# A change to a kernel

A Trainium2 kernel in Tile for eight cores. Each change is traced through the code before it is run; then its result is given, and at the end why.

## The reference

~~~python
import jax, jax.numpy as jnp
from jax import lax
import numpy as np
D_MODEL = 1024
BATCH = 1
SEQ = 1024
DEPTH = 1
CHUNK = 64
Q_BLOCK = 128
SB_HEADS = 8
SB_HEAD_DIM = 64
SB_WIDTH = SB_HEADS * SB_HEAD_DIM
HG_HEADS = 4
HG_HEAD_DIM = 128
HG_WIDTH = HG_HEADS * HG_HEAD_DIM
N_BRANCH = 2
D_FF = 4 * D_MODEL
IN_COLS = 3 * SB_WIDTH + 4 * HG_WIDTH + N_BRANCH * D_MODEL
EPS = 1e-6
kernel_name = "hybrid_stickbreak_hgrn2_gated_merge"
def rmsnorm(x, g):
    xf = x.astype(jnp.float32)
    y = xf * lax.rsqrt(jnp.mean(xf * xf, axis=-1, keepdims=True) + EPS)
    return y * g.astype(jnp.float32)
def split_heads(t, n_heads):
    b, s, w = t.shape
    return t.reshape(b, s, n_heads, w // n_heads).transpose(0, 2, 1, 3)
def merge_heads(t):
    b, h, s, d = t.shape
    return t.transpose(0, 2, 1, 3).reshape(b, s, h * d)
def stick_breaking_attention(q, k, v):
    b, h, s, dh = q.shape
    nb = s // Q_BLOCK
    scale = dh ** -0.5
    qb = q.reshape(b, h, nb, Q_BLOCK, dh).transpose(2, 0, 1, 3, 4)
    kpos = jnp.arange(s)
    def block(args):
        qi, i = args
        qpos = i * Q_BLOCK + jnp.arange(Q_BLOCK)
        z = jnp.einsum('bhqd,bhkd->bhqk', qi, k) * scale
        mask = kpos[None, :] < qpos[:, None]
        log_beta = jax.nn.log_sigmoid(z)
        log_rem = jnp.where(mask, log_beta - z, 0.0)
        between = lax.cumsum(log_rem, axis=3, reverse=True) - log_rem
        w = jnp.where(mask, jnp.exp(log_beta + between), 0.0)
        return jnp.einsum('bhqk,bhkd->bhqd', w, v)
    out = lax.map(block, (qb, jnp.arange(nb)))
    return out.transpose(1, 2, 0, 3, 4).reshape(b, h, s, dh)
def hgrn2_chunkwise(q, k, v, log_f):
    b, h, s, dk = q.shape
    dv = v.shape[-1]
    nc = s // CHUNK
    def to_chunks(t):
        return t.reshape(b, h, nc, CHUNK, t.shape[-1]).transpose(2, 0, 1, 3, 4)
    qc, kc, vc, gc = to_chunks(q), to_chunks(k), to_chunks(v), to_chunks(log_f)
    causal = jnp.arange(CHUNK)[:, None] >= jnp.arange(CHUNK)[None, :]
    def step(state, inp):
        qi, ki, vi, gi = inp
        bcum = jnp.cumsum(gi, axis=2)
        diff = bcum[:, :, :, None, :] - bcum[:, :, None, :, :]
        decay = jnp.exp(jnp.where(causal[:, :, None], diff, -jnp.inf))
        scores = jnp.einsum('bhtd,bhsd,bhtsd->bhts', qi, ki, decay)
        o = jnp.einsum('bhts,bhse->bhte', scores, vi) \
            + jnp.einsum('bhtd,bhde->bhte', qi * jnp.exp(bcum), state)
        b_last = bcum[:, :, -1:, :]
        k_dec = ki * jnp.exp(b_last - bcum)
        state = jnp.exp(b_last[:, :, 0, :])[..., None] * state \
            + jnp.einsum('bhsd,bhse->bhde', k_dec, vi)
        return state, o
    s0 = jnp.zeros((b, h, dk, dv), jnp.float32)
    _, o = lax.scan(step, s0, (qc, kc, vc, gc))
    return o.transpose(1, 2, 0, 3, 4).reshape(b, h, s, dv)
def hybrid_layer(x, layer, norm1_g, w_in, b_gate, lb_logits, hg_norm_g, w_o_sb, w_o_hg, w_out,
                 norm2_g, w_ff1, w_ff2):
    f32 = jnp.float32
    xn = rmsnorm(x, norm1_g[layer])
    u = xn @ w_in[layer].astype(f32)
    c = np.cumsum([SB_WIDTH, SB_WIDTH, SB_WIDTH, HG_WIDTH, HG_WIDTH, HG_WIDTH, HG_WIDTH, D_MODEL])
    q_sb, k_sb, v_sb, f_raw, i_hg, q_hg, g_hg, gate_sb, gate_hg = jnp.split(u, list(c), axis=-1)
    o_sb = stick_breaking_attention(split_heads(q_sb, SB_HEADS), split_heads(k_sb, SB_HEADS),
                                    split_heads(v_sb, SB_HEADS))
    o_sb = merge_heads(o_sb)
    lb_all = jnp.cumsum(jax.nn.softmax(lb_logits.astype(f32), axis=0), axis=0)
    lb = lb_all[layer]
    sig = jax.nn.sigmoid(f_raw)
    f = lb + (1.0 - lb) * sig
    log_f = jnp.log(f)
    k_hg = (1.0 - lb) * jax.nn.sigmoid(-f_raw)
    o_hg = hgrn2_chunkwise(split_heads(jax.nn.silu(q_hg), HG_HEADS), split_heads(k_hg, HG_HEADS),
                           split_heads(i_hg, HG_HEADS), split_heads(log_f, HG_HEADS))
    o_hg = rmsnorm(o_hg, hg_norm_g[layer].reshape(HG_HEADS, 1, HG_HEAD_DIM))
    o_hg = merge_heads(o_hg) * jax.nn.silu(g_hg)
    bg = b_gate[layer].astype(f32)
    g_a = jax.nn.sigmoid(gate_sb + bg[:D_MODEL])
    g_b = jax.nn.sigmoid(gate_hg + bg[D_MODEL:])
    merged = g_a * (o_sb @ w_o_sb[layer].astype(f32)) + g_b * (o_hg @ w_o_hg[layer].astype(f32))
    h = x.astype(f32) + merged @ w_out[layer].astype(f32)
    hn = rmsnorm(h, norm2_g[layer])
    a = jnp.square(jax.nn.relu(hn @ w_ff1[layer].astype(f32)))
    h = h + a @ w_ff2[layer].astype(f32)
    return h
def setup_float32(seed: int = 0) -> dict:
    key = jax.random.key(0)
    ks = jax.random.split(key, 14)
    f32 = jnp.float32
    def nrm(k, shape, fan_in):
        return jax.random.normal(k, shape, f32) * (fan_in ** -0.5)
    return {
        "x": jax.random.normal(ks[0], (BATCH, SEQ, D_MODEL), f32),
        "norm1_g": 1.0 + 0.05 * jax.random.normal(ks[1], (DEPTH, D_MODEL), f32),
        "w_in": nrm(ks[2], (DEPTH, D_MODEL, IN_COLS), D_MODEL),
        "b_gate": 0.05 * jax.random.normal(ks[3], (DEPTH, N_BRANCH * D_MODEL), f32),
        "lb_logits": 0.5 * jax.random.normal(ks[4], (DEPTH + 1, HG_WIDTH), f32),
        "hg_norm_g": 1.0 + 0.05 * jax.random.normal(ks[5], (DEPTH, HG_WIDTH), f32),
        "w_o_sb": nrm(ks[6], (DEPTH, SB_WIDTH, D_MODEL), SB_WIDTH),
        "w_o_hg": nrm(ks[7], (DEPTH, HG_WIDTH, D_MODEL), HG_WIDTH),
        "w_out": nrm(ks[8], (DEPTH, D_MODEL, D_MODEL), D_MODEL),
        "norm2_g": 1.0 + 0.05 * jax.random.normal(ks[9], (DEPTH, D_MODEL), f32),
        "w_ff1": nrm(ks[10], (DEPTH, D_MODEL, D_FF), D_MODEL),
        "w_ff2": nrm(ks[11], (DEPTH, D_FF, D_MODEL), D_FF),
        "final_g": 1.0 + 0.05 * jax.random.normal(ks[12], (D_MODEL,), f32),
    }
def reference_float32(x, norm1_g, w_in, b_gate, lb_logits, hg_norm_g, w_o_sb, w_o_hg, w_out,
              norm2_g, w_ff1, w_ff2, final_g):
    h = x.astype(jnp.float32)
    for layer in range(DEPTH):
        h = hybrid_layer(h, layer, norm1_g, w_in, b_gate, lb_logits, hg_norm_g, w_o_sb, w_o_hg,
                         w_out, norm2_g, w_ff1, w_ff2)
    return rmsnorm(h, final_g).astype(x.dtype)
_drawn_inputs = setup_float32
def setup_float32(seed=0):
    import zlib
    import numpy as np
    out = dict(_drawn_inputs(seed))
    spreads = {}
    factors = {'b_gate': 6.422, 'lb_logits': 2.921, 'hg_norm_g': 3.533}
    for name, (base, spread) in spreads.items():
        noise = np.random.default_rng([zlib.crc32(name.encode()), seed]).standard_normal(out[name].shape)
        drawn = base * np.exp(spread * noise) if base else spread * noise
        out[name] = __import__('jax').numpy.asarray(drawn.astype(out[name].dtype))
    for name, factor in factors.items():
        out[name] = (out[name] * factor).astype(out[name].dtype)
    return out
def setup_inputs():
    return {k: jnp.asarray(v).astype(jnp.bfloat16) for k, v in setup_float32(0).items()}
def reference(**inputs):
    out = reference_float32(**{k: v.astype(jnp.float32) for k, v in inputs.items()})
    return jax.tree.map(lambda v: v.astype(jnp.bfloat16), out)
~~~

## The kernel

This version passes the check below. Parts that the changes do not touch are left out, as marked.

~~~python
from concourse import mybir
import concourse.bass as bass
from concourse.libnrt import get_dma_mask_from_physical, logical_to_physical_core_id
from concourse.replica_groups import CoreAddress
from concourse.masks import make_identity, make_upper_triangular, make_lower_triangular
BF = mybir.dt.bfloat16
F = mybir.dt.float32
AF = mybir.ActivationFunctionType
ALU = mybir.AluOpType
EPS = 1e-6
GROUPS = [list(range(8))]
NEG = -30000.0
CLAMP = 80.0
NW1 = 17
NW2 = 18
PRE = 8
MID = 14
XA = 640
BIG = 1.0e30
def input_shard_spec():
    return {"x": (None, ("core_a", "core_b", "hbm"), None)}
class Buf:
    def __init__(self, cls, make):
        self.cls, self.make, self.tile, self.users = cls, make, None, 0
    def get(self):
        if self.tile is None:
            self.tile = self.make()
        return self.tile
class Plan:
    ENGS = ("PE", "ACT", "DVE", "POOL", "NET")
    LAT = {"PE": 0.2, "ACT": 0.14, "DVE": 0.12, "POOL": 0.15, "NET": 0.0}
    def __init__(self, caps):
        self.ops, self.writer, self.caps = [], {}, dict(caps)
    def op(self, eng, dur, fn, reads=(), writes=(), bufs=(), hold=()):
        deps = {self.writer[n] for n in list(reads) + list(writes) if n in self.writer}
        i = len(self.ops)
        engs = (eng,) if isinstance(eng, str) else eng
        durs = dur if isinstance(dur, tuple) else (dur,) * len(engs)
        self.ops.append(dict(engs=engs, durs=durs, fn=fn, deps=deps, bufs=list(bufs)))
        for b in list(bufs) + list(hold):
            b.users += 1
        for n in writes:
            self.writer[n] = i
        return i
    def emit(self, order):
        assert sorted(i for i, _ in order) == list(range(len(self.ops)))
        done = set()
        for i, e in order:
            o = self.ops[i]
            assert o["deps"] <= done and self.ENGS[e] in o["engs"]
            done.add(i)
            if o["fn"] is not None:
                o["fn"](self.ENGS[e])
def kernel(tc, ins, outs):
    nc = tc.nc
    out = outs[0]
    x = ins["x"]
    w_in = ins["w_in"][0]
    pid = nc.partition_id()
    half = pid % 2
    hp = (pid // 2) * 2
    hd = pid // 2
    def sync_dep(later, earlier):
        tc.add_manual_dep(later.ins, earlier.ins.name, mybir.DependencyInfo(mybir.DependencyClass.Sync, mybir.DependencyReason.DATA), reason="pace")
    def order_dep(later, earlier):
        tc.add_manual_dep(later.ins, earlier.ins.name, mybir.DependencyInfo(mybir.DependencyClass.NoSync, mybir.DependencyReason.DATA), reason="order")
    import contextlib
    es = contextlib.ExitStack()
    per = es.enter_context(tc.sbuf_pool(name="per", bufs=1))
    psum = es.enter_context(tc.psum_pool(name="psum", bufs=1))
    def mm_bank(dt=F, n=512):
        return psum.tile([128, n], dt, tag="mm", bufs=2, name="mmb")
    def z_bank():
        return psum.tile([128, 512], F, tag="z", bufs=4, name="zb")
    W1 = per.tile([128, 8, 4096], BF, tag="W1", name="W1")
    WOS = per.tile([128, 4, 1024], BF, tag="WOS", name="WOS")
    WOH = per.tile([128, 4, 1024], BF, tag="WOH", name="WOH")
    WOUT = per.tile([128, 8, 1024], BF, name="WOUT")
    ident = per.tile([128, 128], BF, name="ident")
    ones = per.tile([128, 128], BF, name="ones")
    prmT = per.tile([128, 40], F, name="prmT")
    xT = per.tile([128, 8, 128], BF, name="xT")
    gT_all = per.tile([128, 8, 2, 128], BF, name="gT_all")
    oR = per.tile([128, 2, 4, 128], BF, name="oR")
    epst = per.tile([128, 1], F, name="epst")
    ph1 = tc.sbuf_pool(name="ph1", bufs=1)
    p1 = ph1.__enter__()
    apool = tc.sbuf_pool(name="att", bufs=1)
    ap = apool.__enter__()
    earlyA = tc.sbuf_pool(name="earlyA", bufs=1, side="right")
    pa = earlyA.__enter__()
    xnT = pa.tile([128, 8, 8, 128], BF, name="xnT")
    orecv = per.tile([128, 2, 8, 128], BF, name="orecv")
    st_all = per.tile([128, 8, 128], BF, name="st_all")
    ccm = tc.collective(replica_groups=GROUPS, shared_outs=[xnT[:], gT_all[:], orecv[:], st_all[:]], sems=8)
    cc = ccm.__enter__()
    nc.scalar.preload_act_table_set("natural_log_exp_and_others")
    whi = pa.tile([128, 8, 128], BF, name="whi")
    wsb = pa.tile([128, 8, 192], BF, name="wsb")
    wg = pa.tile([128, 8, 256], BF, name="wg")
    prm = pa.tile([24, 128], BF, name="prm")
    prm2 = pa.tile([16, 128], BF, name="prm2")
    wh = [pa.tile([128, 8, 128], BF, name="wh%d" % n) for n in range(3)] + [whi]
    earlyX = tc.sbuf_pool(name="earlyX", bufs=1, side="right")
    px = earlyX.__enter__()
    xo = px.tile([128, 1024], BF, name="xo")
    nc.sync.dma_start(out=xo[:, 0:XA], in_=x[0][:, 0:XA])
    nc.scalar.dma_start(out=xo[:, XA:1024], in_=x[0][:, XA:1024])
    nc.scalar.dma_start(out=WOS[:, 0, 0:512], in_=ins["w_o_sb"][0][0:128, 0:512])
    nc.scalar.dma_start(out=prm[0:8, :], in_=ins["norm1_g"][0].rearrange("(a b) -> a b", b=128))
    nc.scalar.dma_start(out=prm[8:16, :], in_=ins["norm2_g"][0].rearrange("(a b) -> a b", b=128))
    wv3 = w_in.rearrange("(c p) f -> p c f", p=128)
    def load_wh(n):
        off = (1536, 2560, 3072, 2048)[n]
        return nc.sync.dma_start(out=wh[n][:], in_=wv3[:, :, bass.ds(hd * 128 + off, 128)])
    def load_sb(n):
        return nc.sync.dma_start(out=wsb[:, :, n * 64:(n + 1) * 64], in_=wv3[:, :, bass.ds(pid * 64 + n * 512, 64)])
    for n in range(3):
        load_sb(n)
    load_wh(0)
    nc.vector.memset(prm2[:], 0.0)
    nc.sync.dma_start(out=prm2[0:2, :], in_=ins["lb_logits"][:, bass.ds(hd * 128, 128)])
    nc.sync.dma_start(out=prm2[2:4, :], in_=ins["b_gate"][0, bass.ds(pid * 256, 256)].rearrange("(a b) -> a b", b=128))
    nc.sync.dma_start(out=prm2[4:5, :], in_=ins["hg_norm_g"][0:1, bass.ds(hd * 128, 128)])
    nc.vector.memset(ones[:], 1.0)
    make_identity(nc, ident[:])
    nc.gpsimd.dma_start(out=prm[16:24, :], in_=ins["final_g"].rearrange("(a b) -> a b", b=128))
    nc.vector.memset(epst[:], EPS)
    wb = z_bank()
    def warm(n, after=None):
        for _ in range(n):
            m_ = nc.tensor.matmul(wb[:, 0:128], lhsT=ones[:], rhs=ones[:], start=True, stop=True, skip_group_check=True)
            if after is not None:
                order_dep(m_, after)
        return m_
    w_ = warm(26)
    pp = mm_bank(BF, 1024)
    order_dep(nc.tensor.transpose(pp[:, 0:24], prm[:], ident[0:24, 0:24]), w_)
    nc.scalar.copy(prmT[:, 0:24], pp[:, 0:24])
    g1T = prmT[:, 0:8]
    g2T = prmT[:, 8:16]
    xnm = px.tile([128, 8, 128], BF, name="xnm")
    ss = p1.tile([128, 2], F, name="ss")
    xnv = xnm[:].rearrange("p c f -> p (c f)")
    nc.scalar.activation(xnv[:, 0:XA], xo[:, 0:XA], AF.Square, accum_out=ss[:, 0:1])
    nc.vector.tensor_tensor_reduce(xnv[:, XA:1024], xo[:, XA:1024], xo[:, XA:1024], 1.0 / 1024, EPS, ALU.mult, ALU.add, ss[:, 1:2])
    rs = p1.tile([128, 1], F, name="rs")
    nc.scalar.activation(rs[:], ss[:, 0:1], AF.Ln, scale=1.0 / 1024, bias=ss[:, 1:2])
    nc.scalar.activation(rs[:], rs[:], AF.Exp, scale=-0.5)
    xn = px.tile([128, 1024], BF, name="xn")
    pts = [psum.tile([128, 1024], BF, tag="z", bufs=4, name="pt") for _ in range(2)]
    for n, (a, b) in enumerate(((0, 2), (2, 8))):
        nc.vector.tensor_scalar(xn[:, a * 128:b * 128], xo[:, a * 128:b * 128], rs[:], None, op0=ALU.mult)
        for c in range(a, b):
            t_ = nc.tensor.transpose(pts[n][:, c * 128:(c + 1) * 128], xn[:, c * 128:(c + 1) * 128], ident[:])
    for q in range(4):
        cs = slice(q * 2, q * 2 + 2)
        ev = nc.vector.tensor_tensor(xnm[:, cs, :], pts[min(q, 1)][:].rearrange("p (c f) -> p c f", f=128)[:, cs, :],
                                g1T[:, cs].unsqueeze(2).to_broadcast([128, 2, 128]), op=ALU.mult)
        inc = cc.remote_dma_broadcast_einops(xnT[:, cs, :, :], xnm[:, cs, :], remote_sem=cc.sems[q], repeat="R p c f -> S p c R f")
    pt2 = mm_bank(BF, 1024)
    for c in range(8):
        m_ = nc.tensor.transpose(pt2[:, c * 128:(c + 1) * 128], xo[:, c * 128:(c + 1) * 128], ident[:])
        order_dep(m_, t_)
    nc.scalar.copy(xT[:].rearrange("p c f -> p (c f)"), pt2[:])
    w_ = warm(24, m_)
    loads = [load_wh(1), load_wh(3), load_wh(2)]
    sync_dep(loads[0], ev)
    loads.append(nc.sync.dma_start(out=wg[:], in_=wv3[:, :, bass.ds(pid * 256 + 3584, 256)]))
    lbd = p1.tile([128, 1], F, name="lbd")
    for q in range(4):
        cc.wait_inc(cc.sems[q], inc, acquire=[xnT[:, q * 2:q * 2 + 2, :, :]])
    earlyX.__exit__(None, None, None)
    earlyB = tc.sbuf_pool(name="earlyB", bufs=1, side="right", reuse_waits="tile")
    wp = earlyB.__enter__()
    ut = p1.tile([128, 128], BF, name="ut")
    make_upper_triangular(nc, ut[:], val=1.0, diag=False)
    negtri = p1.tile([128, 128], BF, name="negtri")
    make_lower_triangular(nc, negtri[:], val=-1.0, diag=True)
    negm = p1.tile([128, 128], BF, name="negm")
    make_lower_triangular(nc, negm[:], val=NEG, diag=True)
    negones = p1.tile([128, 128], BF, name="negones")
    nc.vector.memset(negones[:], -1.0)
    mb = p1.tile([128, 128], BF, name="mb")
    nc.gpsimd.memset(mb[:], 1.0)
    mb3 = mb[:].rearrange("p (n w) -> p n w", w=8)
    nc.gpsimd.affine_select(out=mb3, in_=mb3, pattern=[[-8, 16], [0, 8]], compare_op=ALU.is_ge, fill=0.0, base=0, channel_multiplier=1)
    nc.gpsimd.affine_select(out=mb3, in_=mb3, pattern=[[8, 16], [1, 8]], compare_op=ALU.is_ge, fill=0.0, base=0, channel_multiplier=-1)
    m8 = p1.tile([128, 128], BF, name="m8")
    nc.gpsimd.memset(m8[:], 0.0)
    m83 = m8[:].rearrange("p (n w) -> p n w", w=16)
    nc.gpsimd.memset(m83[:, :, 8:16], 1.0)
    nc.gpsimd.affine_select(out=m83, in_=m83, pattern=[[-16, 8], [0, 16]], compare_op=ALU.is_ge, fill=0.0, base=0, channel_multiplier=1)
    nc.gpsimd.affine_select(out=m83, in_=m83, pattern=[[16, 8], [0, 16]], compare_op=ALU.is_ge, fill=0.0, base=7, channel_multiplier=-1)
    par = p1.tile([128, 8], F, name="par")
    nc.gpsimd.memset(par[:], 0.0)
    nc.gpsimd.memset(par[:].rearrange("p (a b) -> p a b", b=2)[:, :, 1:2], 1.0)
    flO = p1.tile([128, 1], F, name="flO")
    nc.vector.tensor_copy(flO[:], par[:, bass.ds(pid, 1)])
    flE = p1.tile([128, 1], F, name="flE")
    nc.vector.tensor_scalar(flE[:], flO[:], -1.0, 1.0, op0=ALU.mult, op1=ALU.add)
    def load(dst, src, depth=4):
        d = nc.sync.dma_start(out=dst, in_=src)
        sync_dep(d, loads[-depth])
        loads.append(d)
    def stream(dst, src, piece):
        n = dst.shape[1]
        for a in range(0, n, piece):
            load(dst[:, a:a + piece, :], src[a * 128:(a + piece) * 128, :].rearrange("(a p) f -> p a f", p=128))
    load(WOS[:, 0, 512:1024], ins["w_o_sb"][0][0:128, 512:1024])
    stream(WOS[:, 1:4], ins["w_o_sb"][0][128:512], 1)
    stream(WOH, ins["w_o_hg"][0], 1)
    stream(WOUT, ins["w_out"][0], 1)
    def load_w1(i):
        a, hh = divmod(i, 4)
        load(W1[:, a, hh * 1024:(hh + 1) * 1024], ins["w_ff1"][0, a * 128:(a + 1) * 128, hh * 1024:(hh + 1) * 1024])
    for i in range(NW1):
        load_w1(i)
    xnf = xnT[:].rearrange("p c a f -> p c (a f)")
    QT = p1.tile([128, 1024], BF, name="QT")
    KT = p1.tile([128, 1024], BF, name="KT")
    order_dep(nc.vector.memset(KT[64:128, :], 0.0), ev)
    xo_off = bass.ds(half * 4, 4)
    osend = p1.tile([128, 2, 8, 128], BF, name="osend")
    order_dep(nc.vector.memset(osend[:, 0], 0.0), ev)
    incs, exps, last_pv = {}, [None], [None]
    Sz = [[p1.tile([128, 512], BF, name="Sx%d%d" % (g, j)) for j in range(2)] for g in range(2)]
# ... lines 228 to 230 left out
    gsend = p1.tile([128, 2, 8, 128], BF, name="gsend")
    vp = p1.tile([128, 8, 128], BF, name="vp")
    kT = p1.tile([128, 512], BF, name="kT")
    qT = p1.tile([128, 512], BF, name="qT")
    ggT = p1.tile([128, 512], BF, name="ggT")
    iv = p1.tile([128, 4, 128], BF, name="iv")
    Bx = p1.tile([128, 513], F, name="Bx")
    nc.gpsimd.memset(Bx[:, 0:1], 0.0)
    B = Bx[:, 1:513]
    sT = p1.tile([128, 4, 128], BF, name="sT")
    dec = p1.tile([128, 4], F, name="dec")
    S = p1.tile([128, 4, 128], F, name="S")
    Sb = p1.tile([128, 4, 128], BF, name="Sb")
    Sin = p1.tile([128, 128], BF, name="Sin")
    lb = p1.tile([128, 1], F, name="lb")
    omlb = p1.tile([128, 1], F, name="omlb")
    P = Plan({"mm": 2, "z": 4, "oT0": 1, "oT1": 1, "ze": 2, "sp": 4, "wt": 2, "D": 3, "E": 3, "xc": 2, "sg": 2,
              "ki": 1, "qi": 1, "qG": 1, "qb": 1, "S0": 2, "S1": 2, "X64": 1, "X32": 1, "X16": 1, "X8": 1})
    def new(cls):
# ... lines 250 to 255 left out
        if cls in ("oT0", "oT1"):
            return Buf(cls, lambda: psum.tile([128, 512], F, tag=cls, name=cls))
        if cls == "ze":
            return Buf(cls, lambda: ap.tile([128, 512], F, tag="ze", bufs=2, name="e"))
        if cls == "sp":
            return Buf(cls, lambda: ap.tile([128, 512], BF, tag="sp", bufs=4, name="sp"))
        if cls == "wt":
            return Buf(cls, lambda: ap.tile([128, 512], BF, tag="wt", bufs=2, name="wt"))
        if cls == "D":
            return Buf(cls, lambda: p1.tile([128, 512], F, tag="D", bufs=3, name="D"))
        if cls in ("xc", "sg"):
            return Buf(cls, lambda: wp.tile([128, 512], F, tag=cls, bufs=2, name=cls))
        if cls == "E":
            return Buf(cls, lambda: wp.tile([128, 512], BF, tag="E", bufs=3, name="E"))
        if cls in ("ki", "qi", "qG", "qb", "X64", "X32", "X16", "X8"):
            return Buf(cls, lambda: wp.tile([128, 512], BF, tag=cls, name=cls))
        return Buf(cls, lambda: None)
    MM = 0.263
# ... lines 274 to 277 left out
    DP = ("DVE", "POOL")
    def vg(e):
        return nc.gpsimd if e == "POOL" else nc.vector
    for nm, t_ in (("prm2", 8.8), ("xn0", 8.0), ("xn1", 9.45), ("xn2", 10.9), ("xn3", 12.35), ("whq", 14.4), ("whi", 15.9), ("whg", 17.4), ("wg", 18.9)):
        P.op("NET", t_, None, writes=[nm])
    def copy(e, out_, in_):
        return nc.scalar.copy(out_, in_) if e == "ACT" else nc.vector.tensor_copy(out_, in_)
    def v3(ap_):
        return ap_.rearrange("p (c f) -> p c f", f=128)
    bp = new("mmb")
    def par_tr(e):
        nc.tensor.transpose(bp.get()[:, 0:16], prm2[:], ident[0:16, 0:16])
    def par_copy(e):
        nc.vector.tensor_copy(prmT[:, 24:40], bp.get()[:, 0:16])
        nc.vector.tensor_tensor(lbd[:], prmT[:, 24:25], prmT[:, 25:26], op=ALU.subtract)
    def par_exp(e):
        for t_, sc_ in ((lb, -1.0), (omlb, 1.0)):
            nc.scalar.activation(t_[:], lbd[:], AF.Exp, scale=sc_)
    def par_rec(e):
        for t_ in (lb, omlb):
            nc.vector.tensor_scalar(t_[:], t_[:], 1.0, None, op0=ALU.add)
        for t_ in (lb, omlb):
            nc.vector.reciprocal(t_[:], t_[:])
# ... lines 301 to 304 left out
    def qk_mm(b, hh, cs):
        def fn(e):
            for c in cs:
                nc.tensor.matmul(b.get()[:], lhsT=wsb[:, c, 0:128], rhs=xnf[:, c, hh * 512:(hh + 1) * 512], start=(c == 0), stop=(c == 7))
        return fn
    def h_mm(b, n, cs):
        def fn(e):
            for c in cs:
                nc.tensor.matmul(b.get()[:], lhsT=wh[n][:, c, :], rhs=xnT[:, c, xo_off, :].rearrange("p a f -> p (a f)"), start=(c == 0), stop=(c == 7))
        return fn
    def chunks(mk, b, name, reads, extra):
        for q in range(4):
            P.op("PE", 2 * MM, mk(range(q * 2, q * 2 + 2)), reads=["xn%d" % q] + extra, writes=[name], bufs=[b])
# ... lines 318 to 325 left out
    def v_mm(cs):
        def fn(e):
            for c in cs:
                for tb in (7, 6, 5, 4, 3, 2, 1, 0):
                    nc.tensor.matmul(bv.get()[:, tb * 64:(tb + 1) * 64], lhsT=xnT[:, c, tb, :], rhs=wsb[:, c, 128:192], start=(tb == 7 and c == 0), stop=(c == 7), skip_group_check=True)
        return fn
# ... lines 332 to 338 left out
    def clamp(b, xc):
        return lambda e: nc.vector.tensor_scalar(xc.get()[:], b.get()[:], -CLAMP, None, op0=ALU.max)
    def actf(dst, src, f, **kw):
        def fn(e):
            return nc.scalar.activation(dst.get()[:], src.get()[:], f, **kw)
        return fn
# ... lines 345 to 356 left out
    def silu(n, bank, wname, outw, mul):
        b, x_, s_ = new(bank), new("xc"), new("sg")
        chunks(lambda cs: h_mm(b, n, cs), b, "p%d" % n, [], [wname])
        P.op("DVE", dvf(512), clamp(b, x_), reads=["p%d" % n], writes=["x%d" % n], bufs=[b, x_])
        P.op("ACT", act(512, 1), actf(s_, x_, AF.Exp, scale=-1.0), reads=["x%d" % n], writes=["e%d" % n], bufs=[x_, s_])
        P.op("ACT", act(512, 1), actf(s_, s_, AF.Ln, bias=1.0), reads=["e%d" % n], writes=["l%d" % n], bufs=[s_])
        P.op("ACT", act(512, 1), actf(s_, s_, AF.Exp, scale=-1.0), reads=["l%d" % n], writes=["s%d" % n], bufs=[s_])
        P.op("DVE", 0.66, lambda e: mul(x_.get(), s_.get()), reads=["s%d" % n, "prm"], writes=[outw], bufs=[x_, s_])
    silu(1, "oT1", "whq", "qT", lambda x_, s_: nc.vector.tensor_tensor(qT[:], x_[:], s_[:], op=ALU.mult))
    bi = new("mm")
    def i_mm(tb):
        def fn(e):
            for c in range(8):
                nc.tensor.matmul(bi.get()[:, tb * 128:(tb + 1) * 128], lhsT=xnT[:, c, bass.ds(half * 4 + tb, 1), :].rearrange("p a f -> p (a f)"), rhs=whi[:, c, :], start=(tb == 0 and c == 0), stop=(c == 7), skip_group_check=True)
        return fn
# ... lines 372 to 375 left out
    def dsub(eng, D, w, ref, name):
        def fn(e):
            Bv = B.rearrange("p (n w) -> p n w", w=w)
            r_ = (Bx[:, 0:512].rearrange("p (n w) -> p n w", w=w)[:, :, 0:1] if ref is None else Bv[:, :, ref:ref + 1]).to_broadcast([128, 512 // w, w])
            return (nc.gpsimd if e == "POOL" else nc.vector).tensor_tensor(D.get()[:].rearrange("p (n w) -> p n w", w=w), Bv, r_, op=ALU.subtract)
        P.op(eng, (1.0 if eng == "POOL" else 0.6) if isinstance(eng, str) else tuple(1.0 if x_ == "POOL" else 0.6 for x_ in eng), fn, reads=["B"], writes=[name], bufs=[D])
    def expmul(src, sname, val, vname, dst, name, scale=1.0):
        E = new("E")
        bufs = [src] if src is not None else []
        P.op("ACT", act(512, 1), lambda e: nc.scalar.activation(E.get()[:], src.get()[:] if src is not None else B, AF.Exp, scale=scale), reads=[sname], writes=[name + "E"], bufs=bufs + [E])
        P.op(DP, (dvb(512), pol(512)), lambda e: vg(e).tensor_tensor(dst.get()[:], E.get()[:], val[:], op=ALU.mult), reads=[name + "E", vname], writes=[name], bufs=[E, dst])
# ... lines 387 to 393 left out
    def tr(e):
        for c in range(4):
            nc.tensor.transpose(bk.get()[:, c * 128:(c + 1) * 128], ki.get()[:, c * 128:(c + 1) * 128], ident[:])
    P.op("PE", 0.27, tr, reads=["ki"], writes=["kdp"], bufs=[bk, ki])
    P.op(("ACT", "DVE"), (0.48, 0.6), lambda e: copy(e, E_kd.get()[:], bk.get()[:, 0:512]), reads=["kdp"], writes=["kd"], bufs=[bk, E_kd])
    def kv(e):
        for c in range(4):
            nc.tensor.matmul(bkv.get()[:, c * 128:(c + 1) * 128], lhsT=E_kd.get()[:, c * 128:(c + 1) * 128], rhs=iv[:, c, :], start=(c == 0), stop=True, skip_group_check=True)
    P.op("PE", 0.27, kv, reads=["kd", "iv"], writes=["kv"], bufs=[E_kd, bkv])
    def states(e):
        nc.vector.tensor_copy(S[:, 0, :], bkv.get()[:, 0:128])
        for c in range(1, 4):
            nc.vector.scalar_tensor_tensor(S[:, c, :], S[:, c - 1, :], dec[:, c:c + 1], bkv.get()[:, c * 128:(c + 1) * 128], op0=ALU.mult, op1=ALU.add)
    P.op("DVE", 1.37, states, reads=["kv", "dec"], writes=["S"], bufs=[bkv])
    P.op(DP, (0.34, 1.0), lambda e: vg(e).tensor_copy(Sb[:], S[:]), reads=["S"], writes=["Sb"])
    def st_send(e):
        inc = cc.remote_dma_broadcast_einops(st_all[:], Sb[:, 3, :], remote_sem=cc.sems[4], repeat="R p f -> S p R f")
        cc.wait_inc(cc.sems[4], inc, acquire=[st_all[:]])
# ... lines 412 to 415 left out
    for h in (64, 32, 16, 8):
        w = 2 * h
        D, E, X = new("D"), new("E"), new("X%d" % h)
        Xs[h] = X
        dsub(("DVE", "POOL"), D, w, h - 1, "D%d" % h)
        def lexp(e, D=D, E=E, h=h, w=w):
            Dv = D.get()[:].rearrange("p (n w) -> p n w", w=w)
            Ew = E.get()[:].rearrange("p (n w) -> p n w", w=w)
            nc.scalar.activation(Ew[:, :, 0:h], Dv[:, :, 0:h], AF.Exp, scale=-1.0)
            nc.scalar.activation(Ew[:, :, h:w], Dv[:, :, h:w], AF.Exp)
        def lmul(e, E=E, X=X, h=h, w=w, k=0):
            Xv = X.get()[:].rearrange("p (n w) -> p n w", w=w)
            Ev = E.get()[:].rearrange("p (n w) -> p n w", w=w)
            sl, src = ((slice(0, h), kT), (slice(h, w), qT))[k]
            vg(e).tensor_tensor(Xv[:, :, sl], Ev[:, :, sl], src[:].rearrange("p (n w) -> p n w", w=w)[:, :, sl], op=ALU.mult)
# ... lines 431 to 438 left out
    def score(b, l, r):
        def fn(e):
            for c in range(4):
                cs = slice(c * 128, (c + 1) * 128)
                nc.tensor.matmul(b.get()[:, cs], lhsT=l.get()[:, cs], rhs=r.get()[:, cs], start=(c == 0), stop=True, skip_group_check=True)
        return fn
# ... lines 445 to 455 left out
        def lcopy(e, pl=pl, h=h):
            plv = v3(pl.get()[:])
            for j in range(64 // h):
                s0 = j * 2 * h
                nc.vector.tensor_copy(sT[s0:s0 + h, :, s0 + h:s0 + 2 * h], plv[s0:s0 + h, :, s0 + h:s0 + 2 * h])
# ... lines 461 to 465 left out
    def hout(e):
        for c in range(4):
            cs = slice(c * 128, (c + 1) * 128)
            nc.tensor.matmul(po.get()[:, cs], lhsT=iv[:, c, :], rhs=sT[:, c, :], start=(c == 0), stop=False, skip_group_check=True)
            if c > 0:
                nc.tensor.matmul(po.get()[:, cs], lhsT=Sb[:, c - 1, :], rhs=qi.get()[:, cs], start=False, stop=False, skip_group_check=True)
        nc.tensor.matmul(po.get()[:], lhsT=Sin[:], rhs=qG.get()[:], start=False, stop=True, skip_group_check=True)
# ... lines 473 to 478 left out
    def oh_mul(e):
        incs["oh"] = nc.vector.tensor_tensor(osend[:, 0, bass.ds(half * 4, 4), :], v3(po.get()[:]), v3(og.get()[:]), op=ALU.mult)
    P.op("DVE", 0.65, oh_mul, reads=["og"], writes=["oh"], bufs=[og, po])
    def o_send(n):
        def fn(e):
            incs["o"] = cc.remote_dma_broadcast_einops(orecv[:, n], osend[:, n], remote_sem=cc.sems[6 + n], rearrange="R p S f -> S p R f")
        return fn
# ... lines 486 to 502 left out
        def softplus(e, z=z, e_=e_, sp=sp, r=r, lo=lo, diag=diag):
            nc.vector.scalar_tensor_tensor(sp.get()[:, r], e_.get()[:, r], 80.0, z.get()[:, r], op0=ALU.min, op1=ALU.max)
            if diag:
                nc.vector.tensor_tensor(sp.get()[:, lo:lo + 128], sp.get()[:, lo:lo + 128], ut[:], op=ALU.mult)
        P.op("DVE", dvf(n) + (0.26 if diag else 0), softplus, reads=[u_ + "l"], writes=[u_ + "sp"], bufs=[z, e_, sp])
        def tri(e, z=z, sp=sp, r=r, lo=lo, diag=diag, first=first):
            nc.tensor.matmul(z.get()[:, r], lhsT=negtri[:], rhs=sp.get()[:, r], start=False, stop=False, skip_group_check=True)
            if diag:
                nc.tensor.matmul(z.get()[:, lo:lo + 128], lhsT=ident[:], rhs=negm[:], start=False, stop=first, skip_group_check=True)
# ... lines 512 to 519 left out
        def wexp(e, z=z, wt=wt, r=r):
            exps[0] = nc.scalar.activation(wt.get()[:, r], z.get()[:, r], AF.Exp)
# ... lines 522 to 527 left out
        def pv(e, i=i, g=g, wt=wt, r=r, first=first):
            last_pv[0] = nc.tensor.matmul(oT[g].get()[:, r], lhsT=vp[:, i, :], rhs=wt.get()[:, r], start=first, stop=(i == 0), skip_group_check=True)
# ... lines 530 to 535 left out
                def g_mm(e, b=b, n=n, hh=hh, q=q):
                    for c in range(q * 2, q * 2 + 2):
                        nc.tensor.matmul(b.get()[:], lhsT=wg[:, c, n * 128:(n + 1) * 128], rhs=xnf[:, c, hh * 512:(hh + 1) * 512], start=(c == 0), stop=(c == 7))
                P.op("PE", 2 * MM, g_mm, reads=["wg", "xn3"], writes=["gt%d%d" % (n, hh)], bufs=[b])
            def g_ev(e, b=b, n=n, hh=hh):
                if e == "ACT":
                    nc.scalar.activation(gsend[:, n, hh * 4:hh * 4 + 4, :], v3(b.get()[:]), AF.Identity, bias=prmT[:, 26 + n:27 + n])
                else:
                    nc.vector.tensor_scalar(gsend[:, n, hh * 4:hh * 4 + 4, :], v3(b.get()[:]), prmT[:, 26 + n:27 + n], None, op0=ALU.add)
            P.op(("ACT", "DVE"), (0.57, 0.66), g_ev, reads=["gt%d%d" % (n, hh), "prm"], writes=["gs%d%d" % (n, hh)], bufs=[b])
    def g_send(e):
        incs["g"] = cc.remote_dma_broadcast_einops(gT_all[:], gsend[:], remote_sem=cc.sems[5], rearrange="R p n S f -> S p R n f")
# ... lines 548 to 585 left out
    W2a = pw.tile([128, 16, 1024], BF, name="W2a")
# ... lines 587 to 599 left out
    W2b = p2.tile([128, 16, 1024], BF, name="W2b")
# ... lines 601 to 611 left out
    mT = p2.tile([128, 8, 128], BF, name="mT")
    last_wo = [None]
    def wo(W, n, jj, b, other=None):
# ... lines 615 to 618 left out
        t = p2.tile([128, 4, 128], BF, tag="mt%d" % n, bufs=2, name="t")
# ... lines 620 to 638 left out
    hT = p2.tile([128, 8, 128], F, name="hT")
    hg = p2.tile([128, 8, 128], BF, name="hg")
# ... lines 641 to 654 left out
    aT = p2.tile([128, 32, 128], BF, name="aT")
    def ff1(m4, b, ks):
        for j in range(4):
            for k in ks:
                col = (m4 * 4 + j) * 128
                nc.tensor.matmul(b[:, j * 128:(j + 1) * 128], lhsT=W1[:, k, col:col + 128], rhs=hg[:, k, :], start=(j == 0 and k == 0), stop=(k == 7), skip_group_check=True)
# ... lines 661 to 665 left out
    s4 = p2.tile([128, 4, 128], F, tag="rl", bufs=2, name="s4")
# ... lines 667 to 671 left out
    rb = p2.tile([128, 1, 128], F, name="rb")
    nc.scalar.activation(rb[:, 0, :], bst[:, 0:128], AF.Ln, scale=1.0 / 1024, bias=epst[:])
    nc.scalar.activation(rb[:], rb[:], AF.Exp, scale=-0.5)
    for m4 in range(8):
# ... lines 676 to 678 left out
        r = p2.tile([128, 4, 128], F, tag="rl", bufs=2, name="r")
        nc.vector.scalar_tensor_tensor(r[:], fb[m4][:].rearrange("p (c f) -> p c f", f=128), 0.0, rb[:].to_broadcast([128, 4, 128]), op0=ALU.max, op1=ALU.mult)
        nc.scalar.activation(aT[:, m4 * 4:m4 * 4 + 4, :], r[:], AF.Square)
    NT = (80, 48)
    fin = per.tile([80, 2, 8, 1024], BF, tag="W1", name="fin")
# ... lines 684 to 686 left out
    RNG = ((1, 4, 8), (1, 4, 6, 8))
# ... lines 688 to 704 left out
    BLK = (range(0, 6), range(6, 8))
# ... lines 706 to 708 left out
    def ff2(hf, jj, ks):
        nt = NT[hf]
        for k in ks:
            for j, m in enumerate(BLK[jj]):
                nc.tensor.matmul(bbs[hf][jj][:, j * nt:(j + 1) * nt], lhsT=(W2a if k < 16 else W2b)[:, k % 16, m * 128:(m + 1) * 128], rhs=aT[:, k, hf * 80:hf * 80 + nt],
                                 start=(j == 0 and k == 0 and jj == 0), stop=(k == 31), skip_group_check=True)
    for hf, ks in ((0, range(16)), (1, range(PRE))):
        nc.tensor.matmul(bbs[hf][1][:, 0:2 * NT[hf]].rearrange("p (c f) -> p c f", f=NT[hf]), lhsT=ident[:], rhs=h67[:, :, hf * 80:hf * 80 + NT[hf]], start=True, stop=False, skip_group_check=True)
        for jj in range(2):
            ff2(hf, jj, ks)
    ff2(0, 0, range(16, 32))
    ybs = [p2.tile([128, 8, 80], BF, tag="yb", bufs=2, name="yb") for _ in range(2)]
    t0s = [p2.tile([80, 1024], BF, tag="t0", bufs=2, name="t0") for _ in range(2)]
    sqd = orecv[:, 1].rearrange("p a f -> p (a f)")
    dg = p2.tile([128, 8, 128], BF, name="dg")
    for m in range(8):
        nc.gpsimd.tensor_scalar(dg[:, m], ident[:], prmT[:, 16 + m:17 + m], None, op0=ALU.mult)
    def add_h(hf, jj):
        nt, blk = NT[hf], BLK[jj]
        js = slice(blk[0], blk[-1] + 1)
        return nc.vector.tensor_tensor(ybs[hf][:, js, 0:nt], bbs[hf][jj][:, 0:len(blk) * nt].rearrange("p (c f) -> p c f", f=nt), hT[:, js, hf * 80:hf * 80 + nt], op=ALU.add)
    def squares(hf, jj, sq):
        nt, blk = NT[hf], BLK[jj]
        js = slice(blk[0], blk[-1] + 1)
        if jj:
            zv = bbs[hf][1][:, 0:2 * nt].rearrange("p (c f) -> p c f", f=nt)
            nc.scalar.activation(sq[:, js, 0:nt], zv, AF.Square)
            return nc.vector.tensor_copy(ybs[hf][:, js, 0:nt], zv)
        nc.scalar.activation(sq[:, js, 0:nt], ybs[hf][:, js, 0:nt], AF.Square)
    def turn(hf, jj):
        nt, pts = NT[hf], {}
        for m in BLK[jj]:
            if m in (0, 4):
                pts[m] = psum.tile([128, 512], F, tag="oT%d" % (m // 4), name="pt")
            elif m == 6:
                pts[m] = mm_bank()
            o = 0 if m < 4 else 4 if m < 6 else 6
            nc.tensor.matmul(pts[o][0:nt, (m - o) * 128:(m - o + 1) * 128], lhsT=ybs[hf][:, m, 0:nt], rhs=dg[:, m], start=(m == o), stop=True, skip_group_check=True)
        return pts
    def rows(hf, pts):
        for m, pt in pts.items():
            n = 512 if m == 0 else 256
            copy("DVE" if m else "ACT", t0s[hf][0:NT[hf], m * 128:m * 128 + n], pt[0:NT[hf], 0:n])
    sq = orecv[:, 0]
    for hf in range(2):
        nt, t0 = NT[hf], t0s[hf]
        if hf:
            ff2(1, 0, range(MID + 4, 32))
        add_h(hf, 0)
        squares(hf, 0, sq)
        s3 = sqd[:, 0:3 * nt].rearrange("p (a f) -> p a f", f=nt)
        nc.gpsimd.tensor_tensor(s3, sq[:, 0:3, 0:nt], sq[:, 3:6, 0:nt], op=ALU.add)
        if hf:
            ff2(1, 1, range(PRE, 26))
        else:
            ff2(1, 0, range(PRE, PRE + 5))
        pts = turn(hf, 0)
        if hf:
            ff2(1, 1, range(26, 32))
        else:
            ff2(1, 0, range(PRE + 5, MID))
            ff2(0, 1, range(16, 32))
        rows(hf, pts)
        squares(hf, 1, sq)
        if not hf:
            ff2(1, 0, range(MID, MID + 4))
        bss = mm_bank()[0:nt, 0:1]
        for i, l_ in enumerate((s3[:, 0], s3[:, 1], s3[:, 2], sq[:, 6, 0:nt], sq[:, 7, 0:nt])):
            nc.tensor.matmul(bss, lhsT=l_, rhs=ones[:, 0:1], start=(i == 0), stop=(i == 4))
        pts = turn(hf, 1)
        ry = p2.tile([80, 1], F, tag="ry", bufs=2, name="ry")
# ... lines 780 to 787 left out
~~~

## The check

Each version is built for the chip and then run in the instruction-level simulator with its race detector on. The run must end, and the outputs must be finite and agree with the reference within bounds. A version can fail by a data race, a semaphore race, a deadlock, NaN or inf, wrong values, a read of memory that it has not written, or a refusal by the build. The simulator fills memory that was never written with NaN and refuses most reads of bytes that still belong to an earlier tile. Tile gives a tile its slot at its first write; tiles of one tag take their slots in the order in which the code first writes them, while other ready work may be reordered; a deadlock over slots is found when the kernel is built. The race detector takes semaphore waits and drains, with what follows from them, as order. Queue order serves between TensorE's matmuls and transposes, except in the row-tile case below; on another engine it does not order a compute instruction's write after an earlier compute instruction's read, whatever the distance. It also counts as data races, when nothing orders them, two engines on one PSUM bank and 32-partition quadrant, reads included; two matmuls from different row tiles of one tiling mode into one bank and quadrant; and two Pool instructions in which different Q7 cores both read or both write the same 16 partitions, the cores being counted from each operand's start partition. A wait on an engine's compute instruction covers its earlier compute instructions. Most reads of SBUF or PSUM bytes last written under another tensor's name are refused, padding included.

## Change 1, to the kernel above

~~~diff
--- before.py
+++ after.py
@@ -13,8 +13,8 @@
 CLAMP = 80.0
 NW1 = 17
 NW2 = 18
-PRE = 8
-MID = 14
+PRE = 7
+MID = 12
 XA = 640
 BIG = 1.0e30
 def input_shard_spec():
~~~

### Trace

1. The single hunk alters two constants. `PRE` goes from 8 to 7 and `MID` from 14 to 12. In the printed code both are used only as `ks` bounds in calls to `ff2`. Those calls write the PSUM tiles `bbs[1][0]` and `bbs[1][1]`, reading `W2a`/`W2b` and `aT`. No shape, tag, semaphore or tile changes.

2. Does every k from 0 to 31 still reach `bbs[1][0]` exactly once? The calls in code order are:
   - `(1, range(PRE))`: 0..6.
   - `ff2(1, 0, range(PRE, PRE + 5))` in the first pass: 7..11.
   - `ff2(1, 0, range(PRE + 5, MID))`: range(12, 12), which is empty.
   - `ff2(1, 0, range(MID, MID + 4))`: 12..15.
   - `ff2(1, 0, range(MID + 4, 32))` with hf=1: 16..31.

   The counts 7+5+0+4+16 give 32, with no repeat and no hole. Before, they were 8+5+1+4+14 = 32.

3. Does the same hold for `bbs[1][1]`? The preload loop runs `for jj in range(2)` over 0..6. Then `ff2(1, 1, range(PRE, 26))` gives 7..25 and `ff2(1, 1, range(26, 32))` gives 26..31. That is 7+19+6 = 32, so `MID` plays no part in this half.

4. Could the empty range break something? `ff2` is only `for k in ks:` around matmuls, returns nothing, and none of the printed calls takes a result from it. With `range(12, 12)` it emits nothing, and the next line `ff2(0, 1, range(16, 32))` follows `turn(0, 0)` directly. The removed k=13 call carried no wait of its own. Each `turn` matmul writes `pts` and reads `ybs`/`dg`; Tile records those dependences whatever TensorE does between them. An ordering loss would need the removed matmuls to be an explicit dependency anchor, and no printed `order_dep` names one.

5. Flags: `start=(j == 0 and k == 0 and jj == 0)` is true once for hf=1, at k=0 in the preload. Since range(7) still contains 0, that matmul is still the first into the jj=0 block. For j=1..5 at k=0 the bits were cleared by that start, so the first write overwrites, as the Trainium skill's PSUM page describes. For jj=1 the identity matmul with `start=True` writes `0:2 * NT[hf]`, and k=0 adds to it. The `stop` at k=31 lies in the last range of each block. Each tile's start still precedes its additions in code order.

6. Can the start of one tile clear another's bits now? How `bbs` is allocated is left out, so bank sharing cannot be read there. The starts themselves, however, keep their order: hf=0 identity and k=0, then hf=1 identity and k=0, all before or inside the preload. The constants move only non-start matmuls, none across a start into `bbs`. The later starts in `turn` and `bss` go to the separate tiles `oT0`, `oT1` and `mm`.

7. Weight choice: `(W2a if k < 16 else W2b)[:, k % 16, ...]`. The call for MID, once 14..17, straddled the two tiles; now 12..15 stays in `W2a` and 16..31 takes `W2b` indices 0..15. Every index is within 16. The loads are in left-out lines; whether they mention `PRE` or `MID` cannot be said. In the printed code Tile tracks the read of each piece against its write, so a later or earlier read only changes waiting time.

8. Is a result consumed before its sum is complete? `add_h(1, 0)` reads `bbs[1][0]` after the call for 16..31, placed above it under `if hf:`. `squares(1, 1, sq)` reads `bbs[1][1]` after 26..31. For hf=0 the bounds are the literals 16 and 32, unaffected. `turn(1, 0)` sits between 7..25 and 26..31 of jj=1, and reads only `ybs` blocks 0..5, already written.

9. Slot cycles: `pts`, `bss`, `ry`, `ybs` are requested and first written in the same order as before. The moved matmuls write tiles that already hold slots since the preload. So no tag's sequence changes and no new wait cycle arises. A PSUM conflict between TensorE and the readers would need an untracked pair in one bank; accesses within one tile are serialized by Tile and live tiles hold separate banks.

10. Weighing: the summation order in k is still ascending for each tile, so even the rounding is expected to match. The riskiest place is the now empty `range(PRE + 5, MID)`, closed by the next `range(MID, MID + 4)` beginning at 12 where the previous stopped. The forecast is that the check is passed, with left-out uses of the constants as the remaining doubt.

Verdict before the run: it passes the check (chance of passing: 96 in 100).

### Result

The version passed the check.

## Why change 1 passed

A near version gave wrong values:

~~~text
AssertionError: relative error 5.695307e-02 > 2e-2
assert 0.05695306690374473 < 0.02
~~~

From that version to this one:

~~~diff
--- before.py
+++ after.py
@@ -14,5 +14,5 @@
 NW1 = 17
 NW2 = 18
-PRE = 8
+PRE = 7
 MID = 12
 XA = 640
~~~

The risk in this edit is coverage of the accumulation index in `bbs[1][0]`. It is filled by five calls whose ends meet only if `MID` is at least `PRE + 5`: `range(PRE)`, `range(PRE, PRE + 5)`, `range(PRE + 5, MID)`, `range(MID, MID + 4)`, `range(MID + 4, 32)`. Here `PRE + 5` is 12 and `MID` is 12. The third range is empty and the fourth starts where the second ended: 7 + 5 + 0 + 4 + 16 = 32 terms, each k once.

In the near version `PRE = 8` and `MID = 12`. The second range is 8..12, `range(13, 12)` is silently empty, and `range(MID, MID + 4)` starts again at 12. So k = 12 is accumulated twice, 33 terms, in blocks 0..5 of the second half's 48 rows. No matmul for k = 12 carries `start`, so the extra product adds. Its message, relative error 5.695307e-02 > 2e-2, fits an extra finite term; it names no line, but `PRE` is the only differing one.

`bbs[1][1]` is covered either way, since `range(PRE, 26)` continues from `range(PRE)`. The rule comes from the code's ranges; that a matmul without `first_mm` adds where the bit is set is from the Trainium skill's PSUM page.

On a chip. No chip run of this version is shown, and a pass in the simulator leaves that open.

The trace in hindsight. The forecast was right. Step 2 decided it: its counts 7+5+0+4+16, and 8+5+1+4+14 for the passing kernel, both recount to 32, and it located the empty range at its exact edge. Step 8 is false in a detail: `turn(1, 0)` "reads only `ybs` blocks 0..5"; it also reads `rhs=dg[:, m]`, as step 4 says. Nothing follows from it, because the change does not touch `dg`. Steps 6 and 7 leaned on left-out lines for the allocation of `bbs` and the weight loads; the pass settles that no left-out use of the two constants breaks the simulated run.

To carry over. When constants that split one accumulation over several `range` calls are changed, list the k values of every call and check that each appears exactly once; an inverted range such as `range(13, 12)` is silently empty and the next call can repeat a term.
